# Rework of the SSD intra-chunk decay matrices: cumulative sums staged through DRAM, broadcast back and exponentiated per head, with the causal mask moved to the score tile

A Trainium2 kernel in Tile, reviewed for correctness before it was run.

## The reference

~~~python
import math
import jax, jax.numpy as jnp
from jax import lax
import numpy as np
D_MODEL = 1024
BATCH = 1
SEQ = 512
DEPTH = 2
CHUNK = 64
N_A_LAYERS = DEPTH // 2
N_B_LAYERS = DEPTH - N_A_LAYERS
SSM_EXPAND = 2
D_INNER = SSM_EXPAND * D_MODEL
SSM_HEAD_DIM = 64
SSM_HEADS = D_INNER // SSM_HEAD_DIM
SSM_GROUPS = 8
SSM_HEADS_PER_GROUP = SSM_HEADS // SSM_GROUPS
D_STATE = 128
D_CONV = 4
CONV_DIM = D_INNER + 2 * SSM_GROUPS * D_STATE
D_IN_PROJ = 2 * D_INNER + 2 * SSM_GROUPS * D_STATE + SSM_HEADS
DT_MIN = 1e-3
DT_MAX = 1e-1
SB_HEADS = 16
SB_HEAD_DIM = D_MODEL // SB_HEADS
SB_WIDTH = SB_HEADS * SB_HEAD_DIM
Q_BLOCK = 128
D_FF = 4 * D_MODEL
DEEPNORM_ALPHA = (2 * DEPTH) ** 0.25
DEEPNORM_BETA = (8 * DEPTH) ** -0.25
LN_EPS = 1e-5
RMS_EPS = 1e-5
kernel_name = "ssd_stickbreak_yoco_deepnorm_trunk"
def layer_norm(x, g, b):
    xf = x.astype(jnp.float32)
    mu = jnp.mean(xf, axis=-1, keepdims=True)
    var = jnp.mean(jnp.square(xf - mu), axis=-1, keepdims=True)
    return ((xf - mu) * lax.rsqrt(var + LN_EPS) * g.astype(jnp.float32) + b.astype(jnp.float32)).astype(x.dtype)
def causal_depthwise_conv(u, w, b):
    c = u.shape[-1]
    y = lax.conv_general_dilated(
        u, w[:, None, :], window_strides=(1,), padding=[(D_CONV - 1, 0)],
        dimension_numbers=("NWC", "WIO", "NWC"), feature_group_count=c)
    return y + b
def segsum(a):
    t = a.shape[-1]
    cs = jnp.cumsum(a, axis=-1)
    diff = cs[..., :, None] - cs[..., None, :]
    mask = jnp.tril(jnp.ones((t, t), dtype=bool))
    return jnp.where(mask, diff, -jnp.inf)
def ssd_chunked_scan(x, da, bm, cm):
    b, l, h, p = x.shape
    c = l // CHUNK
    g, r, n = SSM_GROUPS, SSM_HEADS_PER_GROUP, D_STATE
    xc = x.reshape(b, c, CHUNK, g, r, p)
    bc = bm.reshape(b, c, CHUNK, g, n)
    cc = cm.reshape(b, c, CHUNK, g, n)
    a = da.astype(jnp.float32).reshape(b, c, CHUNK, g, r).transpose(0, 1, 3, 4, 2)
    a_cs = jnp.cumsum(a, axis=-1)
    decay_mat = jnp.exp(segsum(a))
    cb = jnp.einsum("bclgn,bcsgn->bcgls", cc, bc)
    y_diag = jnp.einsum("bcgls,bcgrls,bcsgrp->bclgrp", cb, decay_mat, xc)
    decay_states = jnp.exp(a_cs[..., -1:] - a_cs)
    states = jnp.einsum("bclgn,bcgrl,bclgrp->bcgrpn", bc, decay_states, xc).astype(jnp.float32)
    block_decay = jnp.exp(a_cs[..., -1])
    def step(carry, inp):
        s_c, d_c = inp
        return carry * d_c[..., None, None] + s_c, carry
    init = jnp.zeros((b, g, r, p, n), jnp.float32)
    _, prev = lax.scan(step, init, (jnp.moveaxis(states, 1, 0), jnp.moveaxis(block_decay, 1, 0)))
    prev = jnp.moveaxis(prev, 0, 1)
    y_off = jnp.einsum("bclgn,bcgrpn,bcgrl->bclgrp", cc, prev, jnp.exp(a_cs))
    return (y_diag + y_off).reshape(b, l, h, p).astype(x.dtype)
def mamba2_mixer(u, w_in, conv_w, conv_b, dt_bias, a_log, d_skip, norm_w, w_out):
    b, l, _ = u.shape
    zxbcdt = u @ w_in
    z = zxbcdt[..., :D_INNER]
    xbc = zxbcdt[..., D_INNER:D_INNER + CONV_DIM]
    dt_raw = zxbcdt[..., D_INNER + CONV_DIM:]
    xbc = jax.nn.silu(causal_depthwise_conv(xbc, conv_w, conv_b))
    xs = xbc[..., :D_INNER]
    bm = xbc[..., D_INNER:D_INNER + SSM_GROUPS * D_STATE].reshape(b, l, SSM_GROUPS, D_STATE)
    cm = xbc[..., D_INNER + SSM_GROUPS * D_STATE:].reshape(b, l, SSM_GROUPS, D_STATE)
    dt = jax.nn.softplus((dt_raw + dt_bias).astype(jnp.float32))
    a = -jnp.exp(a_log.astype(jnp.float32))
    xh = xs.reshape(b, l, SSM_HEADS, SSM_HEAD_DIM)
    y = ssd_chunked_scan(xh * dt[..., None].astype(xh.dtype), dt * a, bm, cm)
    y = (y + xh * d_skip[:, None]).reshape(b, l, D_INNER)
    yg = (y * jax.nn.silu(z)).astype(jnp.float32).reshape(b, l, SSM_GROUPS, D_INNER // SSM_GROUPS)
    yg = yg * lax.rsqrt(jnp.mean(jnp.square(yg), axis=-1, keepdims=True) + RMS_EPS)
    y = (yg.reshape(b, l, D_INNER) * norm_w.astype(jnp.float32)).astype(u.dtype)
    return y @ w_out
def shared_kv(h, w_k, w_v):
    b, l, _ = h.shape
    k = (h @ w_k).reshape(b, l, SB_HEADS, SB_HEAD_DIM).transpose(0, 2, 1, 3)
    v = (h @ w_v).reshape(b, l, SB_HEADS, SB_HEAD_DIM).transpose(0, 2, 1, 3)
    return k, v
def stick_breaking_attention(u, w_q, k, v, w_o):
    b, l, _ = u.shape
    q = (u @ w_q).reshape(b, l, SB_HEADS, SB_HEAD_DIM).transpose(0, 2, 1, 3) * (SB_HEAD_DIM ** -0.5)
    nb = l // Q_BLOCK
    kb = jnp.moveaxis(k.reshape(b, SB_HEADS, nb, Q_BLOCK, SB_HEAD_DIM), 2, 0)
    vb = jnp.moveaxis(v.reshape(b, SB_HEADS, nb, Q_BLOCK, SB_HEAD_DIM), 2, 0)
    idx = jnp.arange(Q_BLOCK)
    diag_mask = idx[None, :] < idx[:, None]
    later = (idx[:, None] > idx[None, :]).astype(jnp.float32)
    outs = []
    for i in range(nb):
        qi = q[:, :, i * Q_BLOCK:(i + 1) * Q_BLOCK]
        def step(carry, inp, qi=qi):
            acc, o = carry
            kj, vj, is_diag = inp
            z = jnp.einsum("bhqd,bhkd->bhqk", qi, kj).astype(jnp.float32)
            valid = jnp.logical_or(jnp.logical_not(is_diag), diag_mask)
            lo = jnp.where(valid, jax.nn.log_sigmoid(-z), 0.0)
            after = jnp.einsum("bhqj,js->bhqs", lo, later) + acc[..., None]
            logw = jnp.where(valid, z + lo + after, -jnp.inf)
            o = o + jnp.einsum("bhqk,bhkd->bhqd", jnp.exp(logw).astype(vj.dtype), vj).astype(jnp.float32)
            acc = acc + jnp.sum(lo, axis=-1)
            return (acc, o), None
        init = (jnp.zeros((b, SB_HEADS, Q_BLOCK), jnp.float32),
                jnp.zeros((b, SB_HEADS, Q_BLOCK, SB_HEAD_DIM), jnp.float32))
        xs = (kb[:i + 1][::-1], vb[:i + 1][::-1], jnp.arange(i + 1) == 0)
        (_, o_i), _ = lax.scan(step, init, xs)
        outs.append(o_i.astype(u.dtype))
    o = jnp.concatenate(outs, axis=2)
    o = o.transpose(0, 2, 1, 3).reshape(b, l, SB_WIDTH)
    return o @ w_o
def squared_relu_mlp(h, w1, w2):
    return jnp.square(jax.nn.relu(h @ w1)) @ w2
def setup_inputs(seed: int = 0) -> dict:
    key = jax.random.key(seed)
    ks = jax.random.split(key, 20)
    f32 = jnp.float32
    def nrm(k, shape, scale):
        return jax.random.normal(k, shape, f32) * scale
    x = nrm(ks[0], (BATCH, SEQ, D_MODEL), 1.0)
    ssm_w_in = nrm(ks[1], (N_A_LAYERS, D_MODEL, D_IN_PROJ), D_MODEL ** -0.5)
    ssm_conv_w = jax.random.uniform(ks[2], (N_A_LAYERS, D_CONV, CONV_DIM), f32, -0.5, 0.5)
    ssm_conv_b = nrm(ks[3], (N_A_LAYERS, CONV_DIM), 0.02)
    dt = jnp.exp(jax.random.uniform(ks[4], (N_A_LAYERS, SSM_HEADS), f32)
                 * (math.log(DT_MAX) - math.log(DT_MIN)) + math.log(DT_MIN))
    dt = jnp.maximum(dt, 1e-4)
    ssm_dt_bias = dt + jnp.log(-jnp.expm1(-dt))
    ssm_a_log = jnp.log(jax.random.uniform(ks[5], (N_A_LAYERS, SSM_HEADS), f32, 1.0, 16.0))
    ssm_d = 1.0 + nrm(ks[6], (N_A_LAYERS, SSM_HEADS), 0.1)
    ssm_norm_w = 1.0 + nrm(ks[7], (N_A_LAYERS, D_INNER), 0.1)
    ssm_w_out = nrm(ks[8], (N_A_LAYERS, D_INNER, D_MODEL), D_INNER ** -0.5 * DEEPNORM_BETA)
    sb_w_k = nrm(ks[9], (D_MODEL, SB_WIDTH), D_MODEL ** -0.5)
    sb_w_v = nrm(ks[10], (D_MODEL, SB_WIDTH), D_MODEL ** -0.5 * DEEPNORM_BETA)
    sb_w_q = nrm(ks[11], (N_B_LAYERS, D_MODEL, SB_WIDTH), D_MODEL ** -0.5)
    sb_w_o = nrm(ks[12], (N_B_LAYERS, SB_WIDTH, D_MODEL), SB_WIDTH ** -0.5 * DEEPNORM_BETA)
    mlp_w1 = nrm(ks[13], (DEPTH, D_MODEL, D_FF), D_MODEL ** -0.5)
    mlp_w2 = nrm(ks[14], (DEPTH, D_FF, D_MODEL), D_FF ** -0.5 * DEEPNORM_BETA)
    ln_mix_g = 1.0 + nrm(ks[15], (DEPTH, D_MODEL), 0.05)
    ln_mix_b = nrm(ks[16], (DEPTH, D_MODEL), 0.02)
    ln_mlp_g = 1.0 + nrm(ks[17], (DEPTH, D_MODEL), 0.05)
    ln_mlp_b = nrm(ks[18], (DEPTH, D_MODEL), 0.02)
    return {"x": x, "ssm_w_in": ssm_w_in, "ssm_conv_w": ssm_conv_w, "ssm_conv_b": ssm_conv_b,
            "ssm_dt_bias": ssm_dt_bias, "ssm_a_log": ssm_a_log, "ssm_d": ssm_d,
            "ssm_norm_w": ssm_norm_w, "ssm_w_out": ssm_w_out, "sb_w_k": sb_w_k, "sb_w_v": sb_w_v,
            "sb_w_q": sb_w_q, "sb_w_o": sb_w_o, "mlp_w1": mlp_w1, "mlp_w2": mlp_w2,
            "ln_mix_g": ln_mix_g, "ln_mix_b": ln_mix_b, "ln_mlp_g": ln_mlp_g, "ln_mlp_b": ln_mlp_b}
def reference(x, ssm_w_in, ssm_conv_w, ssm_conv_b, ssm_dt_bias, ssm_a_log, ssm_d, ssm_norm_w,
              ssm_w_out, sb_w_k, sb_w_v, sb_w_q, sb_w_o, mlp_w1, mlp_w2,
              ln_mix_g, ln_mix_b, ln_mlp_g, ln_mlp_b):
    h = x
    k = v = None
    for layer in range(DEPTH):
        if layer < N_A_LAYERS:
            i = layer
            mix = mamba2_mixer(h, ssm_w_in[i], ssm_conv_w[i], ssm_conv_b[i], ssm_dt_bias[i],
                               ssm_a_log[i], ssm_d[i], ssm_norm_w[i], ssm_w_out[i])
        else:
            if layer == N_A_LAYERS:
                k, v = shared_kv(h, sb_w_k, sb_w_v)
            j = layer - N_A_LAYERS
            mix = stick_breaking_attention(h, sb_w_q[j], k, v, sb_w_o[j])
        h = layer_norm(DEEPNORM_ALPHA * h + mix, ln_mix_g[layer], ln_mix_b[layer])
        h = layer_norm(DEEPNORM_ALPHA * h + squared_relu_mlp(h, mlp_w1[layer], mlp_w2[layer]),
                       ln_mlp_g[layer], ln_mlp_b[layer])
    return h
_drawn_inputs = setup_inputs
def setup_inputs(seed=0):
    import zlib
    import numpy as np
    out = dict(_drawn_inputs(seed))
    spreads = {}
    factors = {'ssm_conv_b': 4.123}
    for name, (base, spread) in spreads.items():
        noise = np.random.default_rng([zlib.crc32(name.encode()), seed]).standard_normal(out[name].shape)
        drawn = base * np.exp(spread * noise) if base else spread * noise
        out[name] = __import__('jax').numpy.asarray(drawn.astype(out[name].dtype))
    for name, factor in factors.items():
        out[name] = (out[name] * factor).astype(out[name].dtype)
    return out
~~~

## The kernel before

This version passed the check below.

Parts that the change does not touch are left out, as marked.

~~~python
from contextlib import ExitStack
import numpy as np
import concourse.bacc as _bacc
import concourse.bass as bass
import concourse.tile as tile
from concourse import bass_utils, mybir
from concourse._compat import with_exitstack
from concourse.masks import make_identity
F32 = mybir.dt.float32
F32R = mybir.dt.float32r
AF = mybir.ActivationFunctionType
ALU = mybir.AluOpType
PSUM = bass.MemoryType.PSUM
P = 128
T = 512
D = 1024
KD = D // P
NT = T // P
DI = 2048
G = 8
H = 32
HP = 64
NS = 128
FF = 4096
AH = 16
ALPHA = (2 * 2) ** 0.25
LN_EPS = 1e-5
RMS_EPS = 1e-5
@with_exitstack
def trunk(ctx: ExitStack, tc: tile.TileContext, io):
    nc = tc.nc
    cp = ctx.enter_context(tc.tile_pool(name="cp", bufs=1))
    ap = ctx.enter_context(tc.tile_pool(name="ap", bufs=5))
    wp = ctx.enter_context(tc.tile_pool(name="wp", bufs=4))
    lp = ctx.enter_context(tc.tile_pool(name="lp", bufs=2))
    ps = ctx.enter_context(tc.tile_pool(name="ps", bufs=4, space=PSUM))
    def psum(tag, shape, name):
        return ps.tile(shape, F32, tag=tag, name=name, bufs=4)
    def act_tile(name, dt=F32, shape=(P, KD, T)):
        return ap.tile(list(shape), dt, tag="act", name=name, bufs=5)
    def act_pair(name):
        return act_tile(name + "h", F32R), act_tile(name + "l", F32R)
    def f(x):
        return x.bitcast(F32)
    nc.scalar.preload_act_table_set("natural_log_exp_and_others")
    mhalf = cp.tile([P, 1], F32, name="mhalf")
    cw = cp.tile([P, 32, 4], F32, name="cw")
    cb_ = cp.tile([P, 32], F32, name="cbias")
    hv = cp.tile([P, 3, H], F32, name="hv")
    nw = cp.tile([P, 16], F32, name="nw")
    ones_r = cp.tile([P, P], F32R, name="ones_r")
    one = f(ones_r)
    nc.vector.memset(one, 1.0)
    warm = psum("bg", [P, 4, P], "warm")
    for _ in range(14):
        nc.tensor.matmul(warm, ones_r, ones_r.unsqueeze(1).to_broadcast([P, 4, P]), start=True, stop=True)
    ident = cp.tile([P, P], F32, name="ident")
    make_identity(nc, ident)
    tri_le = cp.tile([P, P], F32R, name="tri_le")
    nc.gpsimd.affine_select(tri_le, one, pattern=[[1, P]], compare_op=ALU.is_ge, fill=0.0,
                            base=0, channel_multiplier=-1)
    tri_gt = cp.tile([P, P], F32R, name="tri_gt")
    nc.gpsimd.affine_select(tri_gt, one, pattern=[[-1, P]], compare_op=ALU.is_gt, fill=0.0,
                            base=0, channel_multiplier=1)
    none_r = cp.tile([P, P], F32R, name="none_r")
    nc.vector.tensor_scalar(none_r, one, -1.0, None, ALU.mult)
    ntri_ge = cp.tile([P, P], F32R, name="ntri_ge")
    nc.gpsimd.affine_select(ntri_ge, f(none_r), pattern=[[-1, P]], compare_op=ALU.is_ge, fill=0.0,
                            base=0, channel_multiplier=1)
    nc.gpsimd.memset(mhalf, -0.5)
    stream = []
    marks = []
# ... lines 73 to 82 left out
    M_ORDER = (0, 4, 1, 5, 2, 6, 3, 7)
# ... lines 84 to 123 left out
    taken = [0]
    extra = [None, 0, 0, True, 0]
    alt = {}
    sums = {}
    depth = [2]
    def emit_w():
# ... lines 130 to 137 left out
        def fetch(src, tag=None):
            if tag is not None:
                raw = pool.tile([P, 1024], F32, tag=tag, name=f"{tag}{i}", bufs=2)
            elif pool is not None and i % (2 + rb) >= 2:
                raw = pool.tile([P, 1024], F32, tag="rawx", name=f"wr{i}", bufs=rb)
            else:
                raw = wp.tile([P, 1024], F32, tag="raw", name=f"wr{i}", bufs=2)
            nc.sync.dma_start(raw, src)
            return raw
        item = stream[i]
# ... lines 148 to 164 left out
        else:
            hi = px.tile([P, 1024], F32R, tag="hi" + sfx, name=f"wh{i}", bufs=b)
            lo = px.tile([P, 1024], F32R, tag="lo" + sfx, name=f"wl{i}", bufs=b)
        nc.scalar.copy(hi, raw)
        eng = nc.gpsimd if extra[3] and i % 4 == 1 else nc.vector
        eng.tensor_sub(lo, raw, f(hi))
        ready.append((hi, lo))
    def prefetch(n):
        while len(ready) < min(len(stream), taken[0] + n):
            emit_w()
    def load_w(src):
# ... lines 176 to 179 left out
        return ready[i]
    def mm3(out, a, b, start, stop, skip=False):
        nc.tensor.matmul(out, a[0], b[0], start=start, stop=False, skip_group_check=skip)
        nc.tensor.matmul(out, a[0], b[1], start=False, stop=False, skip_group_check=skip)
        return nc.tensor.matmul(out, a[1], b[0], start=False, stop=stop, skip_group_check=skip)
    def proj(out, w, r, c0=0, c1=T):
        for _ in proj_steps(out, w, r, c0, c1):
# ... lines 187 to 228 left out
    def tok_out(name, act, srcs, v, first, tags, groups=None, after=None):
        nk = srcs.shape[1]
        for n in range(2):
            pts = [psum(tags[n], [P, T], f"{name}_{n}{t}") for t in range(NT)]
            ws = [None] * nk
            def step(i, t):
# ... lines 235 to 272 left out
    class Norm:
        def __init__(self, v, idx, name, final=False):
            self.v, self.idx, self.name, self.final = v, idx, name, final
            self.sums = idx % 2 == 1
            self.rs = lp.tile([P, NT], F32, tag="rs", name=f"{name}_rs", bufs=2)
            if self.sums:
                x = lp.tile([P, NT, 14], F32, tag="sums", name=f"{name}_sums", bufs=1)
                self.sm, self.nm, self.sq = x[:, :, 0:2], x[:, :, 2:3], x[:, :, 4:6]
                self.junk = None
            else:
                self.st = lp.tile([P, NT, 2, 6], F32, tag="st", name=f"{name}_st", bufs=1)
                self.mv = lp.tile([P, NT, 2], F32, tag="mv", name=f"{name}_mv", bufs=1)
# ... lines 285 to 295 left out
        def __call__(self, grp):
# ... lines 297 to 313 left out
            def shift(t, c0, c1, w):
# ... lines 315 to 317 left out
                else:
                    nc.vector.scalar_tensor_tensor(vs, vs, self.mv[:, t, 0:1], w, ALU.subtract, ALU.mult)
            def scale(t, c0, c1, b):
                vs = v[:, t, c0:c1]
                self.end = nc.vector.scalar_tensor_tensor(vs, vs, self.rs[:, t:t + 1], b, ALU.mult, ALU.add)
# ... lines 323 to 336 left out
        def turn(self, grp):
# ... lines 338 to 344 left out
            w = (t1 - t0) * P
            for mm in range(KD // 2):
                pt = psum("bg", [P, 2, w], f"{nm}_b{mm}{t0}")
                for j in range(2):
                    m = 2 * mm + j
                    for t in grp:
                        nc.tensor.transpose(pt[:, j, (t - t0) * P:(t - t0 + 1) * P], v[:, t, m * P:(m + 1) * P], ident)
                ms = slice(2 * mm, 2 * mm + 2)
                cs = slice(t0 * P, t1 * P)
                nc.scalar.copy(hh[:, ms, cs], pt)
                nc.vector.tensor_sub(hl[:, ms, cs], pt, f(hh[:, ms, cs]))
    PAIRS = [(0, 1), (2, 3)]
    M0 = 4
    def mlp_first(layer, ln, ws):
        ws = ws + [load_w(w1_tile(layer, m)) for m in range(len(ws), M0)]
        pts = [psum("mm", [P, T], f"f1_{layer}0{m}") for m in range(M0)]
        for c in range(2):
            for m in range(M0):
                proj(pts[m], ws[m], ln.hl, c * 256, c * 256 + 256)
        return pts
    def mlp(layer, ln, nxt, pts):
        v, h_ = ln.v, ln.hl
        W = P * 2
        rows = {1: (2, 3), 2: (0, 1)}
        cols = {1: slice(W, 2 * W), 2: slice(0, W)}
        started = set()
        with tc.tile_pool(name=f"mlp{layer}", bufs=1, reuse_waits="tile") as mp:
            extra[:] = [mp, 2, 0, False, marks[1 + 2 * layer]]
            depth[0] = 4
            def add(row, n, pts, stats=False, js=(0, 1)):
                for j in js:
                    t = rows[row][j]
                    vs = v[:, t, n * T:(n + 1) * T]
                    if (t, n) not in started:
                        started.add((t, n))
                        nc.vector.scalar_tensor_tensor(vs, vs, ALPHA, pts[j], ALU.mult, ALU.add)
                    elif stats:
                        nc.vector.scalar_tensor_tensor(vs, vs, 1.0, pts[j], ALU.mult, ALU.add,
                                                       accum_out=nxt.sm[:, t, n:n + 1])
                    else:
                        nc.vector.tensor_add(vs, pts[j], vs)
            for q in range(4):
                last = q == 3
                R = act_tile(f"r{layer}{q}")
                L = act_tile(f"l{layer}{q}", F32R).rearrange("p (a k) (b t) -> p a (k b) t", a=4, b=2)
                def part(nm):
                    return mp.tile([P, 4, W], F32R, tag=nm, name=f"{nm}{layer}{q}")
                A = {nm: (part("h" + nm), L[:, i] if i < 4 else part("l" + nm))
                     for i, nm in enumerate(("P1", "P5", "P6", "P7", "P2", "P3", "P4"))}
                def evac(m, pt):
                    r = R[:, m, :]
                    nc.scalar.activation(r, pt, AF.Relu)
                    nc.scalar.activation(r, r, AF.Square)
                def prepare(c):
                    ks, k2 = slice(2 * c, 2 * c + 2), slice(4 + 2 * c, 6 + 2 * c)
                    a11, a21, a12, a22 = R[:, ks, cols[1]], R[:, ks, cols[2]], R[:, k2, cols[1]], R[:, k2, cols[2]]
                    s1, s2 = (mp.tile([P, 2, W], F32, tag=nm, name=f"{nm}{layer}{q}{c}") for nm in ("u1", "u2"))
                    def split(nm, src):
                        h, l = (x[:, ks, :] for x in A[nm])
                        nc.scalar.copy(h, src)
                        nc.vector.tensor_sub(l, src, f(h))
                    split("P1", a11)
# ... lines 407 to 416 left out
                for i in range(8):
                    if q == 0 and i < M0:
                        pt = pts[i]
                    else:
                        w = load_w(w1_tile(layer, 8 * q + i))
                        pt = psum("mm", [P, T], f"f1_{layer}{q}{i}")
                        proj(pt, w, h_)
                    evac(M_ORDER[i], pt)
# ... lines 425 to 427 left out
                def bank(tag, nm):
                    return [psum(tag, [P, T], f"{nm}{layer}{q}{j}") for j in range(2)]
                def product(nm, pts, start=True, js=(0, 1), mid=None, ws=None):
                    ah, al = A[nm]
                    ws = {} if ws is None else ws
                    for s in range(2):
# ... lines 434 to 437 left out
                        for kk in range(2):
                            k, c = 2 * s + kk, slice(kk * T, (kk + 1) * T)
                            for j in js:
                                x = slice(j * P, (j + 1) * P)
                                end = mm3(pts[j], (ah[:, k, x], al[:, k, x]), (ws[s][0][:, c], ws[s][1][:, c]),
                                          start and k == 0, k == 3, skip=True)
                    return ws, end
                def by_token(nm, pts, then):
                    ws, end = product(nm, pts, False, (0,))
                    then(0)
                    with tc.issue_after(end.ins):
                        product(nm, pts, False, (1,), None, ws)
                    then(1)
                X = bank("bg", "X")
                product("P1", X)
                add(1, 0, X)
                Y = bank("bg", "Y")
                product("P5", Y)
                add(2, 1, Y)
                product("P6", X, False)
                add(1, 1, X)
                if last:
# ... lines 460 to 463 left out
                Z = bank("mm", "Z")
                product("P4", Z)
                add(2, 0, Z)
                if last:
                    def row2(j):
                        add(2, 0, X, True, (j,))
                        add(2, 1, X, True, (j,))
                        if nxt.final:
                            nxt((rows[2][j],))
                    def row1(j):
                        add(1, 1, Y, True, (j,))
                        nxt((rows[1][j],))
                    by_token("P7", X, row2)
                else:
                    product("P7", X, False)
                    add(2, 0, X)
                    add(2, 1, X)
                Z = bank("mm", "V")
                if last and not nxt.final:
                    nxt(rows[2])
                    with tc.issue_after(nxt.end.ins):
                        product("P2", Z)
                        add(1, 0, Z, True)
                        product("P3", Y, False, mid=lambda: nxt.turn(rows[2]))
                        add(1, 1, Y, True)
                        nxt(rows[1])
                        nxt.turn(rows[1])
                    continue
                product("P2", Z)
# ... lines 493 to 495 left out
                else:
                    product("P3", Y, False)
                    add(1, 1, Y)
        extra[:] = [None, 0, 0, False, 0]
        depth[0] = 2
    def ssm(sp, nxt_ln):
        x_h, x_l = act_pair("x_")
        def load_dt():
            raw = wp.tile([P, 1024], F32, tag="raw", name="wdt", bufs=2)[:, :KD * H]
            nc.sync.dma_start(raw, io["w_dt"])
            raw = raw.rearrange("p (k h) -> p k h", k=KD)
            w = [wp.tile([P, 1024], F32R, tag=t, name=f"wdt{t}", bufs=4) for t in ("hi", "lo")]
            wv = [x.rearrange("p (k h) -> p k h", k=KD) for x in w]
            for x in w:
                nc.gpsimd.memset(f(x), 0.0)
            nc.scalar.copy(wv[0][:, :, :H], raw)
            nc.vector.tensor_sub(wv[1][:, :, :H], raw, f(wv[0][:, :, :H]))
            return w
        xf = act_tile("xf")
        for i, (k0, k1) in enumerate(((0, 1), (1, 2), (2, 4), (4, 6), (6, 8))):
            nc.sync.dma_start(xf[:, k0:k1, :], io["xT"][:, k0:k1, :])
            if i == 0:
                wdt = load_dt()
                prefetch(1)
            if i == 1:
                prefetch(2)
            for k in range(k0, k1):
                nc.scalar.copy(x_h[:, k, :], xf[:, k, :])
                nc.vector.tensor_sub(x_l[:, k, :], xf[:, k, :], f(x_h[:, k, :]))
        nc.scalar.dma_start(hv, io["hvec"].partition_broadcast(P))
        nc.scalar.dma_start(cw, io["conv_w"])
        nc.scalar.dma_start(cb_, io["conv_b"])
        nc.scalar.dma_start(nw, io["norm_w"])
        x_ = (x_h, x_l)
        CH = [P, NT, H]
        B4 = [P, 2, 4, HP]
        S4 = [P, 4, P]
        def pair(name, shape, tag, bufs):
            return tuple(sp.tile(shape, F32R, tag=tag + s, name=name + s, bufs=bufs) for s in "hl")
        def small(name, dt=F32):
            return sp.tile(CH, dt, name=name)
        def tmp(name):
            return sp.tile([P, T], F32, tag="xt", name=name, bufs=2).rearrange("p (a c h) -> p a c h", a=4, c=NT)
        dt = small("dt")
        da_h = small("da_h", F32R)
        da_l = small("da_l", F32R)
        E = small("E")
        bdec = small("bdec")
        dec_s = small("dec_s")
        def time_steps():
            w = wdt
            pd = psum("mm", [P, T], "pdt")
            proj(pd, w, x_)
            dT = sp.tile([P, T], F32, tag="cacc", name="dT", bufs=3)
            nc.scalar.copy(dT, pd)
            pdt = psum("bg", [P, NT, P], "pdtt")
            for t in range(NT):
                nc.tensor.transpose(pdt[:, t, :], dT[:, t * P:(t + 1) * P], ident)
            t1, t2 = tmp("dtt1"), tmp("dtt2")
            u, e, den, q = t1[:, 0], t1[:, 1], t1[:, 2], t1[:, 3]
            nc.vector.tensor_tensor(u, pdt[:, :, :H], hv[:, 0, :].unsqueeze(1).to_broadcast(CH), op=ALU.add)
            nc.scalar.activation(e, u, AF.Abs)
            nc.scalar.activation(e, e, AF.Exp, scale=-1.0)
            nc.vector.tensor_scalar(den, e, 2.0, None, ALU.add)
            nc.vector.reciprocal(den, den)
            nc.vector.tensor_mul(e, e, den)
            nc.vector.tensor_mul(q, e, e)
            nc.vector.tensor_scalar(den, q, 1.0 / 15.0, None, ALU.mult)
            for n in range(6, 0, -1):
                nc.vector.scalar_tensor_tensor(den, den, 1.0 / (2 * n + 1), q, ALU.add, ALU.mult)
            nc.vector.scalar_tensor_tensor(e, den, 1.0, e, ALU.add, ALU.mult)
            nc.vector.tensor_scalar(u, u, 0.0, None, ALU.max)
            nc.vector.scalar_tensor_tensor(dt, e, 2.0, u, ALU.mult, ALU.add)
            ea = t2[:, 0, 0, :]
            nc.scalar.activation(ea, hv[:, 1, :], AF.Exp)
            da = t2[:, 1]
            nc.vector.scalar_tensor_tensor(da, dt, -1.0, ea.unsqueeze(1).to_broadcast(CH), ALU.mult, ALU.mult)
            nc.vector.tensor_copy(da_h, da)
            nc.vector.tensor_sub(da_l, da, f(da_h))
            pa = psum("bg", CH, "pacs")
            pt_ = psum("bg", CH, "ptot")
            for o, l in ((pa, tri_le), (pt_, ones_r)):
                nc.tensor.matmul(o, l, da_h, start=True, stop=False)
                nc.tensor.matmul(o, l, da_l, start=False, stop=True)
            nc.scalar.activation(E, pa, AF.Exp)
            nc.scalar.activation(bdec, pt_, AF.Exp)
            dd = t2[:, 2]
            nc.scalar.copy(dd, pa)
            nc.vector.tensor_tensor(dd, pt_, dd, op=ALU.subtract)
            nc.scalar.activation(dec_s, dd, AF.Exp)
        batch = {"silu": [], "exp": []}
        def table_order(kind, ins):
            for other in batch["exp" if kind == "silu" else "silu"]:
                tc.add_manual_dep(ins.ins, other.ins.name,
                                  mybir.DependencyInfo(mybir.DependencyClass.NoSync, mybir.DependencyReason.DATA),
                                  reason="activation table order")
            batch[kind].append(ins)
        def conv(pt, ch, name):
            acc = sp.tile([P, T], F32, tag="cacc", name=f"ca_{name}", bufs=3)
            nc.scalar.activation(acc, pt, AF.Identity, bias=cb_[:, ch:ch + 1], scale=cw[:, ch, 3:4])
            for s in range(1, 4):
                nc.vector.scalar_tensor_tensor(acc[:, s:], pt[:, :T - s], cw[:, ch, 3 - s:4 - s], acc[:, s:],
                                               ALU.mult, ALU.add)
            table_order("silu", nc.scalar.activation(acc, acc, AF.Silu))
            return acc
        def v4(t):
            return t.rearrange("p c (h d) -> p c h d", h=4)
        def v3(t):
            return t.rearrange("p (h d) -> p h d", h=4)
        class Group:
            def __init__(self, g):
                self.g = g
        def in_bc(q, j):
            g, nm = q.g, "BC"[j]
            w = load_w(io["w_bc"][g, j])
            pt = psum("mm", [P, T], f"p{nm}{g}")
            yield from proj_steps(pt, w, x_)
            acc = conv(pt, 16 + 8 * j + g, f"{nm}{g}")
            hl = pair(f"{nm}{g}", [P, T], nm, 1 + j)
            nc.vector.tensor_copy(hl[0], acc)
            nc.vector.tensor_sub(hl[1], acc, f(hl[0]))
# ... lines 617 to 619 left out
            q.B = hl
            pt = psum("bg", [P, NT, P], f"pbt{g}")
            for c in range(NT - 1):
                nc.tensor.transpose(pt[:, c, :], acc[:, c * P:(c + 1) * P], ident)
            q.bt = pair(f"bt{g}", [P, NT - 1, P], "bt", 1)
            nc.scalar.copy(q.bt[0], pt[:, :NT - 1, :])
            nc.vector.tensor_sub(q.bt[1], pt[:, :NT - 1, :], f(q.bt[0]))
        def in_x(q, j):
# ... lines 628 to 630 left out
            w = load_w(io["w_x"][2 * g + j])
            pt = psum("mm", [P, T], f"px{g}{j}")
            yield from proj_steps(pt, w, x_)
            q.xs.append(conv(pt, 2 * g + j, f"x{g}{j}"))
        def in_xt(q):
            g = q.g
            q.xd = sp.tile([P, NT, 4, 2, HP], F32R, tag="xd", name=f"xd{g}", bufs=1)
            q.xe = pair(f"xe{g}", [P, NT - 1, 256], "xe", 1)
            q.dx = sp.tile([P, NT, 256], F32, tag="dx", name=f"dx{g}", bufs=1)
            hs = slice(4 * g, 4 * g + 4)
            for cc in range(2):
                pt = psum("bg", [P, 2, 256], f"pxt{g}{cc}")
                for i in range(2):
                    c = 2 * cc + i
                    for j in range(2):
                        nc.tensor.transpose(pt[:, i, j * P:(j + 1) * P], q.xs[j][:, c * P:(c + 1) * P], ident)
                cs = slice(2 * cc, 2 * cc + 2)
                nc.vector.tensor_tensor(v4(q.dx[:, cs, :]), v4(pt),
                                        hv[:, 2, hs].unsqueeze(1).unsqueeze(3).to_broadcast(B4), op=ALU.mult)
                xt = sp.tile([P, T], F32, tag="xt", name=f"xt{g}{cc}", bufs=2).rearrange("p (c d) -> p c d", c=2)
                nc.vector.tensor_tensor(v4(xt), v4(pt), dt[:, cs, hs].unsqueeze(3).to_broadcast(B4), op=ALU.mult)
                nc.scalar.copy(q.xd[:, cs, :, 0, :], v4(xt))
                nc.vector.tensor_sub(q.xd[:, cs, :, 1, :], v4(xt), f(q.xd[:, cs, :, 0, :]))
                n = 2 - cc
                cs = slice(2 * cc, 2 * cc + n)
                nc.vector.tensor_tensor(v4(xt[:, :n]), v4(xt[:, :n]),
                                        dec_s[:, cs, hs].unsqueeze(3).to_broadcast([P, n, 4, HP]), op=ALU.mult)
                nc.scalar.copy(q.xe[0][:, cs, :], xt[:, :n])
                nc.vector.tensor_sub(q.xe[1][:, cs, :], xt[:, :n], f(q.xe[0][:, cs, :]))
        def in_z(q):
            g = q.g
            q.sz = []
            pts = [psum("mm", [P, 2, 256], f"pz{g}{tp}") for tp in range(2)]
            for j in range(2):
                w = load_w(io["w_z"][g, j])
                for tp in range(2):
                    for i in range(2):
                        ts_ = slice((2 * tp + i) * P, (2 * tp + i + 1) * P)
                        for k in range(4):
                            kk = 4 * j + k
                            c = slice(k * 256, (k + 1) * 256)
                            mm3(pts[tp][:, i, :], (x_h[:, kk, ts_], x_l[:, kk, ts_]), (w[0][:, c], w[1][:, c]),
                                i == 0 and kk == 0, kk == KD - 1, skip=True)
                            yield 0.5
            for tp in range(2):
                sz = sp.tile([P, 2, 256], F32, tag="sz", name=f"sz{g}{tp}", bufs=2)
                table_order("silu", nc.scalar.activation(sz, pts[tp], AF.Silu))
                q.sz.append(sz)
        def decays(q, cs=range(NT)):
            g = q.g
            hs = slice(4 * g, 4 * g + 4)
            if cs[0] == 0:
                q.dec = []
            for c in cs:
                nm = f"{g}_{c}"
                dm = pair(f"dm{nm}", S4, "dm", 1)
                for o, i in zip(dm, (da_h, da_l)):
                    nc.gpsimd.affine_select(o, f(i[:, c, hs]).unsqueeze(2).to_broadcast(S4), pattern=[[0, 4], [1, P]],
                                            compare_op=ALU.is_ge, fill=0.0, base=0, channel_multiplier=-1)
                pseg = psum("bg", S4, f"sg{nm}")
                nc.tensor.matmul(pseg, tri_gt, dm[0], start=True, stop=False)
                nc.tensor.matmul(pseg, tri_gt, dm[1], start=False, stop=True)
                dec = sp.tile(S4, F32, tag="dec", name=f"dec{nm}", bufs=4)
                table_order("exp", nc.scalar.activation(dec, pseg, AF.Exp))
                q.dec.append(dec)
        def scores(q):
            g = q.g
            pcb = psum("bg", [P, NT, P], f"cb{g}")
            for c in range(NT):
                cs = slice(c * P, (c + 1) * P)
                mm3(pcb[:, c, :], (q.B[0][:, cs], q.B[1][:, cs]), (q.C[0][:, cs], q.C[1][:, cs]), True, True)
            q.cbm = sp.tile([P, NT, P], F32, tag="cbm", name=f"cbm{g}", bufs=1)
            nc.scalar.copy(q.cbm, pcb)
            nc.gpsimd.affine_select(q.cbm, q.cbm, pattern=[[0, NT], [1, P]], compare_op=ALU.is_ge, fill=0.0,
                                    base=0, channel_multiplier=-1)
            q.pr = [None] * NT
            q.W = [None] * NT
        def front(q, c):
            g = q.g
            hs = slice(4 * g, 4 * g + 4)
            nm = f"{g}_{c}"
            dec = q.dec[c]
            eng = nc.gpsimd if c == 3 else nc.vector
            eng.tensor_tensor(dec, dec, q.cbm[:, c, :].unsqueeze(1).to_broadcast(S4), op=ALU.mult)
            W = q.W[c] = pair(f"W{nm}", S4, "W", 2)
            nc.scalar.copy(W[0], dec)
            nc.vector.tensor_sub(W[1], dec, f(W[0]))
            if c < NT - 1:
                pst = psum("bg", [P, 256], f"st{nm}")
                mm3(pst, (q.bt[0][:, c, :], q.bt[1][:, c, :]), (q.xe[0][:, c, :], q.xe[1][:, c, :]), True, True)
                if c == 0:
                    q.prev = sp.tile([P, 256], F32, tag="prev", name=f"pv{nm}", bufs=1)
                    nc.vector.tensor_copy(q.prev, pst)
                else:
                    nc.gpsimd.tensor_tensor(v3(q.prev), v3(q.prev),
                                            bdec[:, c, hs].unsqueeze(2).to_broadcast([P, 4, HP]), op=ALU.mult)
                    nc.vector.tensor_add(q.prev, pst, q.prev)
                nprev = q.prev
                pr = q.pr[c + 1] = pair(f"pr{nm}", [P, 256], "pr", 2)
                nc.scalar.copy(pr[0], nprev)
                nc.vector.tensor_sub(pr[1], nprev, f(pr[0]))
        def back(q, c):
            g = q.g
            hs = slice(4 * g, 4 * g + 4)
            cs = slice(c * P, (c + 1) * P)
            nm = f"{g}_{c}"
            if c == 0:
                q.yg = sp.tile([P, NT, 256], F32, tag="yg", name=f"yg{g}", bufs=1)
                q.ss = sp.tile([P, NT], F32, tag="ss", name=f"ss{g}", bufs=2)
            W, pr = q.W[c], q.pr[c]
            yc = q.yg[:, c, :]
            if c > 0:
                po = psum("bg", [P, 256], f"po{nm}")
                mm3(po, (q.C[0][:, cs], q.C[1][:, cs]), pr, True, True)
                nc.vector.tensor_tensor(v3(yc), v3(po), E[:, c, hs].unsqueeze(2).to_broadcast([P, 4, HP]), op=ALU.mult)
                nc.gpsimd.tensor_add(yc, yc, q.dx[:, c, :])
            py = psum("bg", [P, 4, 2, HP], f"py{nm}")
            for h in range(4):
                xh = q.xd[:, c, h, :, :].rearrange("p s d -> p (s d)")
                ph = py[:, h, :, :].rearrange("p s d -> p (s d)")
                nc.tensor.matmul(ph, W[0][:, h, :], xh, start=True, stop=False)
                nc.tensor.matmul(py[:, h, 0, :], W[1][:, h, :], q.xd[:, c, h, 0, :], start=False, stop=True)
            yl = sp.tile([P, 256], F32, tag="yl", name=f"yl{nm}", bufs=1)
            nc.scalar.copy(v3(yl), py[:, :, 1, :])
            nc.gpsimd.tensor_add(yc, yl, yc if c > 0 else q.dx[:, c, :])
            nc.vector.tensor_tensor(v3(yc), py[:, :, 0, :], v3(yc), op=ALU.add)
        def gate(q, c):
# ... lines 758 to 761 left out
        def finish(q, parts=1):
            g, yg = q.g, q.yg
            n = NT // parts
            for i in range(parts):
                cs = range(i * n, i * n + n)
                ss = q.ss[:, i * n:i * n + n]
                nc.gpsimd.tensor_scalar(ss, ss, 1.0 / 256.0, RMS_EPS, ALU.mult, ALU.add)
                nc.gpsimd.tensor_tensor(ss, ss, mhalf.to_broadcast([P, n]), op=ALU.pow)
                for c in cs:
                    nc.vector.tensor_scalar(yg[:, c, :], yg[:, c, :], q.ss[:, c:c + 1], None, ALU.mult)
                for j in range(2):
                    kt = 2 * g + j
                    pt = psum("bg", [P, n * P], f"pyt{g}{j}{i}")
                    for ci, c in enumerate(cs):
                        nc.tensor.transpose(pt[:, ci * P:(ci + 1) * P], yg[:, c, j * P:(j + 1) * P], ident)
                    ts_ = slice(i * n * P, (i + 1) * n * P)
                    oh, ol = yT[0][:, kt % 8, ts_], yT[1][:, kt % 8, ts_]
                    nc.scalar.activation(oh, pt, AF.Copy, scale=nw[:, kt:kt + 1])
                    nc.vector.scalar_tensor_tensor(ol, pt, nw[:, kt:kt + 1], f(oh), ALU.mult, ALU.subtract)
        fill = Filler()
        def run(gen):
# ... lines 783 to 793 left out
        for g in range(G):
# ... lines 795 to 830 left out
            if g == G - 1:
                def in_xd(i):
                    x = sp.tile([P, 2, 1024], F32R, tag="xd", name=f"wx{i}", bufs=1)
                    return x[:, 0, :], x[:, 1, :]
                def in_yd(i):
                    return tuple(sp.tile([P, 1024], F32R, tag=t, name=f"w{t}{i}", bufs=1) for t in ("dx", "yg"))
                alt[marks[0] - 4] = in_xd
                alt[marks[0] - 3] = in_yd
            if g % 4 == 3:
                half = g // 4
                if half == 0:
                    v = act_tile("v", F32, (P, NT, D))
                    nc.sync.dma_start(v, io["x"].rearrange("(t p) d -> p t d", p=P))
                    nxt_ln.v = v
                else:
                    nxt_ln.load_rows(lambda j, c0: sp.tile(S4, F32, tag="dec", name=f"lnr{j}{c0}", bufs=4)
                                     .rearrange("p a c -> p (a c)"), T)
                yt = yT
                tok_out(f"so{half}", lambda k, t: tuple(y[:, k, t * P:(t + 1) * P] for y in yt),
                        io["w_so"][half], v, half == 0, ("mm", "mm"),
                        PAIRS if half else None, nxt_ln if half else None)
            cur = nxt
    def attention(ln, nxt):
# ... lines 854 to 857 left out
        with tc.tile_pool(name="att", bufs=2, reuse_waits="tile") as at:
# ... lines 859 to 862 left out
            def pair(name, shape, tag, bufs):
                return tuple(at.tile(shape, F32R, tag=tag + s, name=name + s, bufs=bufs) for s in "hl")
            def v_alloc(pp):
                vp[pp] = at.tile([P, NT, 2, 4, 64], F32R, tag="vp", name=f"vp{pp}", bufs=2)
                return [load_w(io["w_v"][pp, j]) for j in range(2)]
            def vp_w(i):
                x = at.tile([P, 2, 1024], F32R, tag="vp", name=f"wvp{i}", bufs=2)
                return x[:, 0, :], x[:, 1, :]
            def qk_w(i):
                return tuple(at.tile([P, 1024], F32R, tag=n + "2", name=f"w{n}{i}", bufs=2) for n in "qk")
            def v_half(pp, wv, tp):
                pt = psum("mm", [P, 2, 256], f"pv{pp}{tp}")
                for i in range(2):
                    t = 2 * tp + i
                    yield from proj_tok_steps(pt[:, i, :], wv, h_, t, 256)
                for i in range(2):
                    t = 2 * tp + i
                    src = pt[:, i, :].rearrange("p (a b d) -> p a b d", a=2, b=2)
                    a = vp[pp][:, t, :, 0::3, :]
                    nc.scalar.copy(a, src)
                    nc.vector.tensor_sub(vp[pp][:, t, :, 1:3, :], src, f(a))
            def qk_evac(m, j, pt):
                nm = "qk"[j]
                a, b = slice(0, 64), slice(64, 128)
                x = at.tile([P, 2, T], F32R, tag=nm + "2", name=f"{nm}{m}", bufs=2)
                sc = 0.125 if j == 0 else 1.0
                lo = qlz[m % 2] if j == 0 else None
                for hd, (r, o) in enumerate(((a, b), (b, a))):
                    nc.scalar.activation(x[r, hd, :], pt[r, :], AF.Copy, scale=sc)
                    if j == 0:
                        nc.vector.scalar_tensor_tensor(lo[r, hd, :], pt[r, :], sc, f(x[r, hd, :]), ALU.mult,
                                                       ALU.subtract)
                        nc.scalar.activation(x[o, hd, :], pt[r, :], AF.Copy, scale=sc)
                    else:
                        nc.vector.tensor_sub(x[o, hd, :], pt[r, :], f(x[r, hd, :]))
                qk[m, j] = (x, lo)
            def qk_proj(m, j):
                w = load_w(io["w_qk"][m, j])
                pt = psum("mm", [P, T], f"p{'qk'[j]}{m}")
                yield from proj_steps(pt, w, h_)
                qk_evac(m, j, pt)
# ... lines 904 to 911 left out
            def ao_steps(pts, n, tt, ks, first, last):
                for k in ks:
                    w, c = w_out(n, k // 2), slice((k % 2) * T, (k % 2 + 1) * T)
                    for j, t in enumerate(tt):
                        ts_ = slice(t * P, (t + 1) * P)
                        pin[0] = mm3(pts[j], (o[0][:, k, ts_], o[1][:, k, ts_]), (w[0][:, c], w[1][:, c]),
# ... lines 918 to 957 left out
            def z_stage(u):
# ... lines 959 to 975 left out
                e4 = at.tile([P, T], F32, tag="u", name=f"u{nm}", bufs=2)
# ... lines 977 to 988 left out
            def w_stage(u):
# ... lines 990 to 1011 left out
                w = at.tile([P, T], F32, tag="wf", name=f"wf{nm}", bufs=2)[:, :n]
# ... lines 1013 to 1018 left out
            def pv_stage(u):
# ... lines 1020 to 1030 left out
                if b == 2:
                    r, c = slice(64 * hd, 64 * hd + 64), slice(64 - 64 * hd, 128 - 64 * hd)
                    if hd == 0:
                        st[m] = at.tile([P, T], F32, tag="os", name=f"os{m}", bufs=2)
# ... lines 1035 to 1042 left out
            ident_r = at.tile([P, P], F32R, name="ident_r", bufs=1)
            nc.gpsimd.tensor_copy(ident_r, ident)
            hide = at.tile([P, P], F32R, name="hide", bufs=1)
# ... lines 1046 to 1048 left out
            qlz = [at.tile([P, 2, T], F32R, name=f"qlz{i}", bufs=1) for i in range(2)]
# ... lines 1050 to 1094 left out
            nxt.load_rows(lambda j, c0: at.tile([P, T], F32, tag=("u", "wf")[j], name=f"lnr{j}{c0}", bufs=2), T)
# ... lines 1096 to 1102 left out
    with tc.tile_pool(name="ssd", bufs=1, reuse_waits="tile") as sp:
# ... lines 1104 to 1145 left out
def kernel(**inputs):
# ... lines 1147 to 1149 left out
    for n, v in arrs.items():
        io[n] = nc.dram_tensor(n, v.shape, mybir.dt.from_np(v.dtype), kind="ExternalInput").ap()
    io["out"] = nc.dram_tensor("out", (T, D), F32, kind="ExternalOutput").ap()
# ... lines 1153 to 1158 left out
~~~

## The change

The decay matrix of each chunk used to be built from two GpSimd selects and two matmuls per chunk. The new code computes all chunk cumulative sums once in row layout, stores them in a DRAM tile, and broadcasts four head rows per chunk to all partitions by DMA. ScalarE then forms exp(cs[l] - cs[s]) with a per-partition bias. Causality comes from multiplying the scores by `tri_le`, and a fused `ALU.min` with 1.0 caps the unused half before the product, which frees GpSimd, TensorE and PSUM.

~~~diff
--- before.py
+++ after.py
@@ -33,8 +33,9 @@
     ap = ctx.enter_context(tc.tile_pool(name="ap", bufs=5))
     wp = ctx.enter_context(tc.tile_pool(name="wp", bufs=4))
     lp = ctx.enter_context(tc.tile_pool(name="lp", bufs=2))
     ps = ctx.enter_context(tc.tile_pool(name="ps", bufs=4, space=PSUM))
+    dp = ctx.enter_context(tc.tile_pool(name="dp", bufs=1, space=bass.MemoryType.DRAM))
     def psum(tag, shape, name):
         return ps.tile(shape, F32, tag=tag, name=name, bufs=4)
     def act_tile(name, dt=F32, shape=(P, KD, T)):
         return ap.tile(list(shape), dt, tag="act", name=name, bufs=5)
@@ -541,8 +542,10 @@
         da_l = small("da_l", F32R)
         E = small("E")
         bdec = small("bdec")
         dec_s = small("dec_s")
+        ncs = small("ncs")
+        cs_rows = dp.tile([NT, H, P], F32, name="cs_rows")
         def time_steps():
             w = wdt
             pd = psum("mm", [P, T], "pdt")
             proj(pd, w, x_)
@@ -576,8 +579,15 @@
             pt_ = psum("bg", CH, "ptot")
             for o, l in ((pa, tri_le), (pt_, ones_r)):
                 nc.tensor.matmul(o, l, da_h, start=True, stop=False)
                 nc.tensor.matmul(o, l, da_l, start=False, stop=True)
+            pr = psum("mm", [P, P], "pcsr")
+            for i, x in enumerate((da_h, da_l)):
+                nc.tensor.matmul(pr, x.rearrange("p c h -> p (c h)"), tri_le, start=i == 0, stop=i == 1)
+            rows = sp.tile([P, P], F32, name="csr")
+            nc.scalar.copy(rows, pr)
+            nc.sync.dma_start(cs_rows.rearrange("c h t -> (c h) t"), rows)
+            nc.scalar.activation(ncs, pa, AF.Copy, scale=-1.0)
             nc.scalar.activation(E, pa, AF.Exp)
             nc.scalar.activation(bdec, pt_, AF.Exp)
             dd = t2[:, 2]
             nc.scalar.copy(dd, pa)
@@ -681,38 +691,33 @@
             hs = slice(4 * g, 4 * g + 4)
             if cs[0] == 0:
                 q.dec = []
             for c in cs:
-                nm = f"{g}_{c}"
-                dm = pair(f"dm{nm}", S4, "dm", 1)
-                for o, i in zip(dm, (da_h, da_l)):
-                    nc.gpsimd.affine_select(o, f(i[:, c, hs]).unsqueeze(2).to_broadcast(S4), pattern=[[0, 4], [1, P]],
-                                            compare_op=ALU.is_ge, fill=0.0, base=0, channel_multiplier=-1)
-                pseg = psum("bg", S4, f"sg{nm}")
-                nc.tensor.matmul(pseg, tri_gt, dm[0], start=True, stop=False)
-                nc.tensor.matmul(pseg, tri_gt, dm[1], start=False, stop=True)
-                dec = sp.tile(S4, F32, tag="dec", name=f"dec{nm}", bufs=4)
-                table_order("exp", nc.scalar.activation(dec, pseg, AF.Exp))
+                dec = sp.tile(S4, F32, tag="dec", name=f"dec{g}_{c}", bufs=4)
+                nc.sync.dma_start(dec.rearrange("p h t -> p (h t)"),
+                                  cs_rows[c, hs, :].rearrange("h t -> (h t)").partition_broadcast(P))
+                for h in range(4):
+                    i = 4 * g + h
+                    table_order("exp", nc.scalar.activation(dec[:, h, :], dec[:, h, :], AF.Exp,
+                                                            bias=ncs[:, c, i:i + 1]))
                 q.dec.append(dec)
         def scores(q):
             g = q.g
             pcb = psum("bg", [P, NT, P], f"cb{g}")
             for c in range(NT):
                 cs = slice(c * P, (c + 1) * P)
                 mm3(pcb[:, c, :], (q.B[0][:, cs], q.B[1][:, cs]), (q.C[0][:, cs], q.C[1][:, cs]), True, True)
             q.cbm = sp.tile([P, NT, P], F32, tag="cbm", name=f"cbm{g}", bufs=1)
-            nc.scalar.copy(q.cbm, pcb)
-            nc.gpsimd.affine_select(q.cbm, q.cbm, pattern=[[0, NT], [1, P]], compare_op=ALU.is_ge, fill=0.0,
-                                    base=0, channel_multiplier=-1)
+            nc.vector.tensor_tensor(q.cbm, pcb, f(tri_le).unsqueeze(1).to_broadcast([P, NT, P]), op=ALU.mult)
             q.pr = [None] * NT
             q.W = [None] * NT
         def front(q, c):
             g = q.g
             hs = slice(4 * g, 4 * g + 4)
             nm = f"{g}_{c}"
             dec = q.dec[c]
-            eng = nc.gpsimd if c == 3 else nc.vector
-            eng.tensor_tensor(dec, dec, q.cbm[:, c, :].unsqueeze(1).to_broadcast(S4), op=ALU.mult)
+            nc.vector.scalar_tensor_tensor(dec, dec, 1.0, q.cbm[:, c, :].unsqueeze(1).to_broadcast(S4),
+                                           ALU.min, ALU.mult)
             W = q.W[c] = pair(f"W{nm}", S4, "W", 2)
             nc.scalar.copy(W[0], dec)
             nc.vector.tensor_sub(W[1], dec, f(W[0]))
             if c < NT - 1:
~~~

## The check

The check is the build for the chip, then a run in the instruction-level simulator with its race detector on. The run must end, and the outputs must be finite and agree with the reference within bounds. The ways it can end:

A. it passes
B. a data race: two accesses to the same memory (SBUF, PSUM or DRAM) that nothing orders, a PSUM bank conflict among them
C. a semaphore race: a wait that different increments can meet, or an increment or clear that is not ordered with a wait and can change what the wait sees
D. deadlock or hang: instructions wait on each other for ever, whether the build finds the cycle, the simulator stops, or the run times out
E. NaN or inf turns up in an output or on the way
F. wrong values: finite, but they differ from the reference by more than the check allows
G. a read of memory that was never written or still holds another tile's data, or an access out of bounds
H. the build refuses the kernel: no space, an operand or instruction that the hardware rules do not allow, or a check of the builder such as low-precision accumulation
I. the chip stops the program with an error

## The review, before the run

**Numerics of the unmasked half (least trusted).** `dec` now holds exp(cs[l] - cs[s]) for l < s as well, where the exponent is positive. Before, that half was exp(0).
- dt is softplus(dt_raw + bias) with dt_raw close to N(0,1), so its mean is about 1.6·dt0. The decay rate A lies in 1..16.
- Over 127 steps the exponent reaches about 203·dt0·A. At dt0 = 0.1 and A = 10 that is about 200, well above 88.7, where fp32 exp overflows.
- About one head in eight crosses that line, so roughly four of 32 heads put +inf in `dec`.
- The consumer is `scalar_tensor_tensor(dec, dec, 1.0, cbm, ALU.min, ALU.mult)`. It gives min(inf, 1) = 1, then 1·0 = 0. The clamp precedes the product, so inf·0 never forms, and `W` is split only afterwards.
- The outputs stay finite. The remaining exposure is a simulator that rejects a non-finite intermediate.

**Formula.** `tri_le[p, j]` is 1 for p <= j.
- `pa[s]` is the inclusive sum at s. `pr[(c h), t]` is the same sum with the operands swapped.
- Their difference is the sum over s < k <= l, which is what `tri_gt` with the masked `dm` produced.
- The old mask kept l - s >= 0 and `f(tri_le)` is 1 at the same places.

**Precision.** Both sums use the `da_h`/`da_l` split against exact zeros and ones. At |cs| near 300 an fp32 ulp is 3e-5, so the subtraction costs about 1e-5 relative on fast-decaying heads. The reference's `segsum` also subtracts cumulative sums. A tiny positive diagonal residue is clamped to 1.

**DRAM staging.** `rows` has partition index c·32 + h, which matches `cs_rows.rearrange("c h t -> (c h) t")`. The readback `cs_rows[c, hs, :]` is 512 contiguous floats broadcast to 128 partitions, in the h, t order of `dec`. The Trainium skill's DMA: Bandwidth & Descriptors page says that a shared queue does not order a read after a write. Here `cs_rows` is a pool tile, so its access history gives the readback a completion wait.

**`dec` slots.** There are four slots of 2 KiB, allocated at the same program points as before. The first writer is now the SP DMA instead of ScalarE. A reused slot waits for `front`'s in-place multiply, the copy to `W[0]` and the subtraction. Four in-place Exps on disjoint `dec[:, h, :]` follow the DMA as ordinary RAW. The later `lnr` tiles of the same tag keep their order.

**Table order.** Each of the four Exps goes through `table_order`, and its dependencies point only to earlier instructions. The SP DMA carries no such edge, so a cycle with the weight loads is not visible. A stalled dec DMA costs time only.

**PSUM.** `pr` takes one `mm` bank, accumulates with start at i == 0 and stop at i == 1, and is freed after one copy. `pa` stays in `bg` and gains one ScalarE reader. The `pseg` banks disappear. The new score multiply has one PSUM input and one SBUF input, within the one-PSUM-input rule of the skill's PSUM page.

**Space.** The `dm` pair (4 KiB per partition) goes away; `ncs` and `csr` add 1 KiB. The DRAM tile is 64 KiB.

**Operands.** `ncs[:, c, i:i + 1]` is a [128, 1] fp32 bias with i = 4g + h at most 31. Scaled `AF.Copy`, broadcast `in1` in `scalar_tensor_tensor`, and F32R matmuls on `da_h` all occur elsewhere in the passing kernel. `csr`, `ncs` and every read element of `cs_rows` are fully written.

**Unseen.** The `decays` call sites are elided. The old version already needed `time_steps` first through `da_h`, so that order holds.

Chances: A 0.52, B 0.03, C 0.01, D 0.03, E 0.32, F 0.03, G 0.01, H 0.04, I 0.01.

Forecast: A

## The result

The version produced NaN or inf.

~~~text
NonfiniteError: dt.float32@dec1_2_931_set+256:[[512, 128], [1, 128]]_acted has 23 nonfinite elements, 0.140380859375%
~~~

## The repair

A later version passed the same check. Against the failing version:

~~~diff
--- before.py
+++ after.py
@@ -54,21 +54,18 @@
     nc.vector.memset(one, 1.0)
     warm = psum("bg", [P, 4, P], "warm")
     for _ in range(14):
         nc.tensor.matmul(warm, ones_r, ones_r.unsqueeze(1).to_broadcast([P, 4, P]), start=True, stop=True)
     ident = cp.tile([P, P], F32, name="ident")
     make_identity(nc, ident)
     tri_le = cp.tile([P, P], F32R, name="tri_le")
     nc.gpsimd.affine_select(tri_le, one, pattern=[[1, P]], compare_op=ALU.is_ge, fill=0.0,
                             base=0, channel_multiplier=-1)
-    tri_gt = cp.tile([P, P], F32R, name="tri_gt")
-    nc.gpsimd.affine_select(tri_gt, one, pattern=[[-1, P]], compare_op=ALU.is_gt, fill=0.0,
-                            base=0, channel_multiplier=1)
     none_r = cp.tile([P, P], F32R, name="none_r")
     nc.vector.tensor_scalar(none_r, one, -1.0, None, ALU.mult)
     ntri_ge = cp.tile([P, P], F32R, name="ntri_ge")
     nc.gpsimd.affine_select(ntri_ge, f(none_r), pattern=[[-1, P]], compare_op=ALU.is_ge, fill=0.0,
                             base=0, channel_multiplier=1)
     nc.gpsimd.memset(mhalf, -0.5)
     stream = []
     marks = []
     for g in range(G):
@@ -689,40 +686,41 @@
         def decays(q, cs=range(NT)):
             g = q.g
             hs = slice(4 * g, 4 * g + 4)
             if cs[0] == 0:
                 q.dec = []
             for c in cs:
                 dec = sp.tile(S4, F32, tag="dec", name=f"dec{g}_{c}", bufs=4)
                 nc.sync.dma_start(dec.rearrange("p h t -> p (h t)"),
                                   cs_rows[c, hs, :].rearrange("h t -> (h t)").partition_broadcast(P))
+                nc.gpsimd.affine_select(dec, dec, pattern=[[0, 4], [1, P]], compare_op=ALU.is_ge, fill=-1e30,
+                                        base=0, channel_multiplier=-1)
                 for h in range(4):
                     i = 4 * g + h
                     table_order("exp", nc.scalar.activation(dec[:, h, :], dec[:, h, :], AF.Exp,
                                                             bias=ncs[:, c, i:i + 1]))
                 q.dec.append(dec)
         def scores(q):
             g = q.g
             pcb = psum("bg", [P, NT, P], f"cb{g}")
             for c in range(NT):
                 cs = slice(c * P, (c + 1) * P)
                 mm3(pcb[:, c, :], (q.B[0][:, cs], q.B[1][:, cs]), (q.C[0][:, cs], q.C[1][:, cs]), True, True)
             q.cbm = sp.tile([P, NT, P], F32, tag="cbm", name=f"cbm{g}", bufs=1)
-            nc.vector.tensor_tensor(q.cbm, pcb, f(tri_le).unsqueeze(1).to_broadcast([P, NT, P]), op=ALU.mult)
+            nc.scalar.copy(q.cbm, pcb)
             q.pr = [None] * NT
             q.W = [None] * NT
         def front(q, c):
             g = q.g
             hs = slice(4 * g, 4 * g + 4)
             nm = f"{g}_{c}"
             dec = q.dec[c]
-            nc.vector.scalar_tensor_tensor(dec, dec, 1.0, q.cbm[:, c, :].unsqueeze(1).to_broadcast(S4),
-                                           ALU.min, ALU.mult)
+            nc.vector.tensor_tensor(dec, dec, q.cbm[:, c, :].unsqueeze(1).to_broadcast(S4), op=ALU.mult)
             W = q.W[c] = pair(f"W{nm}", S4, "W", 2)
             nc.scalar.copy(W[0], dec)
             nc.vector.tensor_sub(W[1], dec, f(W[0]))
             if c < NT - 1:
                 pst = psum("bg", [P, 256], f"st{nm}")
                 mm3(pst, (q.bt[0][:, c, :], q.bt[1][:, c, :]), (q.xe[0][:, c, :], q.xe[1][:, c, :]), True, True)
                 if c == 0:
                     q.prev = sp.tile([P, 256], F32, tag="prev", name=f"pv{nm}", bufs=1)
                     nc.vector.tensor_copy(q.prev, pst)
~~~

## Which parts matter

Each of these was run through the same check:

- only the part of the repair at lines 63 to 65 (from `tri_gt = cp.tile([P, P], F32R, name="tri_gt")`) of the failing version: produced NaN or inf, as before
- only the part of the repair at lines 698 to 698 (from `for h in range(4):`) of the failing version: passed the check
- only the part of the repair at lines 710 to 710 (from `nc.vector.tensor_tensor(q.cbm, pcb, f(tri_le).unsqueeze(1).to_broadcas`) of the failing version: produced NaN or inf, as before
- only the part of the repair at lines 718 to 719 (from `nc.vector.scalar_tensor_tensor(dec, dec, 1.0, q.cbm[:, c, :].unsqueeze`) of the failing version: produced NaN or inf, as before

## Why

**The fault.** The new `decays` broadcasts the in-chunk cumulative sums `cs[l]` into `dec`. It then runs Exp on every element of the 128 by 128 block, with `bias=ncs[:, c, i:i + 1]`, which is -cs[s] for partition s. Nothing masks the half with l < s before this Exp.

Each da is negative, since da is -dt times exp(a_log). For l >= s the exponent cs[l] - cs[s] is at most zero, apart from rounding. For l < s it is the positive sum of |da| over l < k <= s. fp32 exp overflows above about 88.7, so a head whose |da| adds up to more than that over steps 1 to 127 (counted from 0) of a 128-step chunk puts +inf in `dec`.

The earlier version had no such exponents. It masked `dm` before the matmul with `tri_gt`, so the unused half of `pseg` was 0 and exp(0) = 1.

**The message.** `dec1_2` is the tile named `dec{g}_{c}` with g = 1 and c = 2. Read in elements, `+256` with row step 512 is `dec[:, 2, :]`, so h = 2 and head i = 4·1 + 2 = 6. The suffix `_acted` fits the output of the activation.

The count is 23 of 128·128 = 16384, which is 0.14038 %, as printed. So few elements fit a corner with s near 127 and l near 0. The pairs with s - l >= 122 number 6+5+4+3+2+1 = 21, and those with s - l >= 121 number 28. At about 0.73 per step, |da| crosses 88.7 only over spans of about that length. The message gives no positions, so the corner is inferred.

The later clamp comes too late for this tile. `ALU.min, ALU.mult` runs in `front`, on a tile that the Exp in `decays` has already written. By ordinary arithmetic it would turn +inf into 1 and then 0, but the check stops at the Exp's own result.

**The repair.** The deciding lines are the inserted `nc.gpsimd.affine_select(dec, dec, ..., fill=-1e30, ...)` before the four Exps. They keep l >= s and write -1e30 elsewhere, so Exp gives 0 there and never sees a large positive argument. Run alone, this part passed. It cures the cause: the overflow no longer happens.

Three parts have no share in the cure; each alone still produced NaN or inf.
- Dropping `tri_gt` removes a constant that the failing version no longer used.
- `nc.scalar.copy(q.cbm, pcb)` in place of the `tri_le` product drops a second mask, which is redundant once `dec` is zero in that half.
- The plain `tensor_tensor` in `front` drops the `ALU.min`, which the masked product needs only while the unused half can hold +inf; a finite value times the mask's zero is 0 without it. Without the select it would compute inf·0 (that outcome is not run on its own: the part's run is reported only as NaN or inf).

**Not settled.** The message names one tile. How many other heads and chunks overflow on these inputs is not shown. Whether the failing version's final output would have matched the reference, had the run gone on, was not run.

## On a chip

Probably no wrong output: by the code's arithmetic, min(+inf, 1) times a zero from the `tri_le` mask is 0 before `W` is made, so the checker objects to an intermediate. This rests on the code only; nothing shown states what ScalarE writes when a finite exponent overflows or how VectorE's min treats inf.

## The review in hindsight

The review named the cause and chose another letter. It worked out that the l < s half has positive exponents, put the overflow line at 88.7, and estimated that "roughly four of 32 heads put +inf in `dec`". It then wrote "The outputs stay finite. The remaining exposure is a simulator that rejects a non-finite intermediate", gave that 0.32, and forecast A.

The step that went wrong was to judge the fault by what `W` finally holds. Its forecast leaned, without support, on an inf which a later instruction neutralises going unnoticed, although case E covers a NaN or inf "on the way". The review's own numbers already made an inf in a written tile the expected event.

The code shows the order before any run. The Exp writes `dec` in `decays`, and the `ALU.min` first touches it in `front`, a separate and later instruction. The clamp therefore cannot keep the inf out of `dec`; it only keeps it out of `W`. The rest of the review's findings, on formula, layout, slots and ordering, are consistent with the one-part repair that passed.

## What to carry to other kernels

When a causal mask moves from before an exponential to after it, work out the largest exponent in the half that will be thrown away, with the real chunk length and input ranges. A clamp or a zero mask after the Exp does not stop the Exp's own output from being inf, and a check that inspects intermediate tiles fails there. Mask the argument before the Exp, or bound it there and keep the zero mask on the product, since a bound alone leaves nonzero values in the unused half. Here a select with fill -1e30 ahead of the Exp was enough by itself to pass this check.
